# A change to a kernel

A Trainium2 kernel in raw Bass. Each change is traced through the code before it is run; then its result is given, and at the end why.

## The inputs

From the reference program:

~~~python
D_MODEL = 1024
BATCH = 1
SEQ = 256
DEPTH = 2
DEC_BATCH = 8
DEC_SEQ = 16
PAST_LEN = 256
CHUNK = 64
N_META = 16
HEAD_DIM = 64
N_HEADS_A = D_MODEL // (2 * HEAD_DIM)
N_HEADS_B = D_MODEL // (2 * HEAD_DIM)
N_KV_B = 2
GROUP_B = N_HEADS_B // N_KV_B
WINDOW = 128
WINDOW_CHUNKS = WINDOW // CHUNK
Q_BLOCK = 128
D_FF = 2816
N_EXPERTS = 8
TOP_K = 2
MOE_FF = 1408
EPS = 1e-6
NEG = -1e30
WIDTH_A = N_HEADS_A * HEAD_DIM
WIDTH_B = N_HEADS_B * HEAD_DIM
KV_WIDTH_B = N_KV_B * HEAD_DIM
OFF_QA = 0
OFF_KA = OFF_QA + WIDTH_A
OFF_VA = OFF_KA + WIDTH_A
OFF_FA = OFF_VA + WIDTH_A
OFF_QB = OFF_FA + N_HEADS_A
OFF_KB = OFF_QB + WIDTH_B
OFF_VB = OFF_KB + KV_WIDTH_B
IN_COLS = OFF_VB + KV_WIDTH_B
N_DENSE = (DEPTH + 1) // 2
N_MOE = DEPTH // 2
kernel_name = 'hybrid_fox_swa_stream_step'
_drawn_inputs = setup_inputs
def setup_inputs(seed: int = 0) -> dict:
    key = jax.random.key(seed)
    ks = jax.random.split(key, 28)
    f32 = jnp.float32
    def nrm(k, shape, scale=1.0):
        return jax.random.normal(k, shape, f32) * scale
    swa_rows = min(WINDOW, PAST_LEN)
    return {
        'x_prompt': nrm(ks[0], (BATCH, SEQ, D_MODEL)),
        'x_sample': nrm(ks[1], (DEC_BATCH, DEC_SEQ, D_MODEL)),
        'cache_fox_k': nrm(ks[2], (DEPTH, DEC_BATCH, PAST_LEN, N_HEADS_A, HEAD_DIM)),
        'cache_fox_v': nrm(ks[3], (DEPTH, DEC_BATCH, PAST_LEN, N_HEADS_A, HEAD_DIM)),
        'cache_fox_logf': jax.nn.log_sigmoid(2.0 + nrm(ks[4], (DEPTH, DEC_BATCH, PAST_LEN, N_HEADS_A))),
        'cache_swa_k': nrm(ks[5], (DEPTH, DEC_BATCH, swa_rows, N_KV_B, HEAD_DIM)),
        'cache_swa_v': nrm(ks[6], (DEPTH, DEC_BATCH, swa_rows, N_KV_B, HEAD_DIM)),
        'meta_tokens': nrm(ks[7], (N_META, D_MODEL)),
        'g_attn': 1.0 + nrm(ks[8], (DEPTH, D_MODEL), 0.05),
        'w_in': nrm(ks[9], (DEPTH, D_MODEL, IN_COLS), D_MODEL ** -0.5),
        'b_f': 2.0 + nrm(ks[10], (DEPTH, N_HEADS_A), 0.1),
        'qn_a': 1.0 + nrm(ks[11], (DEPTH, HEAD_DIM), 0.05),
        'kn_a': 1.0 + nrm(ks[12], (DEPTH, HEAD_DIM), 0.05),
        'qn_b': 1.0 + nrm(ks[13], (DEPTH, HEAD_DIM), 0.05),
        'kn_b': 1.0 + nrm(ks[14], (DEPTH, HEAD_DIM), 0.05),
        'sinks': nrm(ks[15], (DEPTH, N_HEADS_B)),
        'w_out': nrm(ks[16], (DEPTH, D_MODEL, D_MODEL), D_MODEL ** -0.5),
        'g_ffn': 1.0 + nrm(ks[17], (DEPTH, D_MODEL), 0.05),
        'w_gate': nrm(ks[18], (N_DENSE, D_MODEL, D_FF), D_MODEL ** -0.5),
        'w_up': nrm(ks[19], (N_DENSE, D_MODEL, D_FF), D_MODEL ** -0.5),
        'w_down': nrm(ks[20], (N_DENSE, D_FF, D_MODEL), D_FF ** -0.5),
        'w_router': nrm(ks[21], (N_MOE, D_MODEL, N_EXPERTS), D_MODEL ** -0.5),
        'b_router': nrm(ks[22], (N_MOE, N_EXPERTS), 0.01),
        'we_gate': nrm(ks[23], (N_MOE, N_EXPERTS, D_MODEL, MOE_FF), D_MODEL ** -0.5),
        'we_up': nrm(ks[24], (N_MOE, N_EXPERTS, D_MODEL, MOE_FF), D_MODEL ** -0.5),
        'we_down': nrm(ks[25], (N_MOE, N_EXPERTS, MOE_FF, D_MODEL), MOE_FF ** -0.5),
    }
def setup_inputs(seed=0):
    import zlib
    import numpy as np
    out = dict(_drawn_inputs(seed))
    spreads = {}
    factors = {'sinks': 2.748}
    for name, (base, spread) in spreads.items():
        noise = np.random.default_rng([zlib.crc32(name.encode()), seed]).standard_normal(out[name].shape)
        drawn = base * np.exp(spread * noise) if base else spread * noise
        out[name] = jnp.asarray(drawn.astype(out[name].dtype))
    for name, factor in factors.items():
        out[name] = (out[name] * factor).astype(out[name].dtype)
    return out
~~~

## The kernel

This version passes the check below. Parts that the changes do not touch are left out, as marked.

~~~python
from contextlib import ExitStack
import numpy as np
import concourse.bass as bass
from concourse import mybir
ALU = mybir.AluOpType
ACT = mybir.ActivationFunctionType
F32 = mybir.dt.float32
F32R = mybir.dt.float32r
U32 = mybir.dt.uint32
I32 = mybir.dt.int32
AX_X = mybir.AxisListType.X
P = 128
DEPTH = 2
D = 1024
KD = D // P
HD = 64
NMETA, SEQ = 16, 256
# ... lines 18 to 20 left out
T = TP + TSM
# ... lines 22 to 42 left out
NT = TM // P
# ... lines 44 to 58 left out
def shape_tables():
# ... lines 60 to 87 left out
    for j in range(NPAIR):
        lo, hi = -2.0 ** -(j + 1), -2.0 ** -(j + 5)
        negslope[:, j, 0] = lo
        negslope[:, j, 1] = hi
        negslope[:, j, 2] = np.where((p // 32) % 2 == 0, lo, hi)
        negslope[:, j, 3] = np.where(row_h == 0, lo, hi)
    bmask = (np.arange(TSM)[:, None] // TSEQ == np.arange(64)[None, :] // 2 % BS).astype(f)
    tri_strict = (p[:, None] < p[None, :]).astype(f)
    iota = np.broadcast_to(p[None, :], (P, P))
    first = np.broadcast_to((np.arange(E)[None, :] < np.arange(E)[:, None]).reshape(1, 64), (P, 64))
    tokid = (np.arange(NT) * P)[None, :] + p[:, None]
    parts = [("ident", ident), ("pm", pm), ("ones", np.ones((P, P))),
             ("mean", np.full((P, P), 1.0 / D)),
             ("negtri", negtri), ("newtri", newtri), ("cmask", cmask), ("mmask", mmask), ("smask", smask), ("dist", dist),
             ("negslope", negslope), ("bmask", bmask), ("tris", tri_strict), ("iota", iota), ("first", first),
             ("tokid", tokid), ("spare", TM + p)]
    off, cols, at = {}, [], 0
    for name, a in parts:
        a = np.asarray(a, f).reshape(P, -1)
        off[name] = (at, a.shape[1])
        cols.append(a)
        at += a.shape[1]
    return np.concatenate(cols, axis=1), off
_TABLES, TO = shape_tables()
NTAB = _TABLES.shape[1]
NTAB_ATT = TO["tris"][0]
NTAB_NORM = TO["negtri"][0]
def unit_plan():
    units = []
    for l in range(DEPTH):
        for pr in range(NPAIR):
            for kind in ("swa", "fox"):
                for s in range(2):
                    units.append(dict(l=l, kind=kind, pr=pr, what="sample", h2=0, s=s, rows=128,
                                      keys=384 if kind == "fox" else 256, d0=DS + 256 * s))
                units[-1]["last_sample"] = True
                if l < DEPTH - 1:
                    units.append(dict(l=l, kind=kind, pr=pr, what="meta", h2=0, q0=0, k0=0, rows=64, keys=NMETA, d0=DM,
                                      tiles=[(0, 0, NMETA)]))
# ... lines 127 to 132 stand in the diff
                    else:
                        units.append(dict(l=l, kind=kind, pr=pr, what="prompt", h2=h2, q0=144, k0=16, rows=128, keys=256,
                                          d0=DB, tiles=[(1, 0, P), (2, P, P)]))
                units[-1]["last"] = True
    g, of_kind = 0, dict(swa=0, fox=0)
    for n, u in enumerate(units):
        u["n"], u["g"], u["ki"] = n, g, of_kind[u["kind"]]
        of_kind[u["kind"]] += 1
        g += u.get("last", False)
# ... lines 142 to 147 stand in the diff
XNF = 4
CBODY = 6
LOOP0, LOOP1 = CBODY, 3 * CBODY
OUTS_PER_LAYER = 17
SQ_PER_LAYER = 2 * KD + NCOL
LAG = 4
VCOL, VHALF = H * HD + P + H, (H * HD + P + H) // 2
VWID, DWID, MGW = 2 * VCOL, FCH // 2 * P, KD // 2 * MB
WIDTH, AT = [], {}
for _l in range(DEPTH):
    AT["v", _l] = len(WIDTH)
    WIDTH += [VWID] * 4
    AT["col", _l] = len(WIDTH)
    WIDTH += [KD * P] * NCOL
    AT["wo", _l] = len(WIDTH)
    WIDTH += [KD * P] * KD
    if _l % 2 == 0:
        AT["gu"] = len(WIDTH)
        WIDTH += [KD * P] * (2 * FCH)
        AT["down"] = len(WIDTH)
        WIDTH += [DWID] * (2 * KD)
AT["moe"] = len(WIDTH)
MPRE = MRAW + SPL
MPER = 24
DOWN = [(0, 0), (2, 0), (0, 1), (1, 0), (1, 1), (2, 1), (3, 0), (3, 1)]
MWIDTH = [MGW] * 16 + [((MCH - MD0) if hf else MD0) * 256 for m, hf in DOWN]
WIDTH += MWIDTH + MWIDTH[:MPRE]
def build(nc, xT, params, w_vf, w_col, w_o, w_gu, w_d, w_egu, w_ed0, w_ed1, w_r, ck_fox, cv_fox, clf,
          ck_swa, cv_swa, tables, o_kfox, o_vfox, o_lf, o_kswa, o_vswa, o_y0, o_y1):
    with ExitStack() as ctx:
        def sb(name, shape, dt=F32):
            return ctx.enter_context(nc.sbuf_tensor(name, shape, dt))
        def sem(name):
            return ctx.enter_context(nc.semaphore(name))
        bank = [ctx.enter_context(nc.psum_tensor(f"bank{i}", [P, 512], F32)) for i in range(8)]
        c_rows = nc.dram_tensor("c_rows", [TM, D + E], F32).ap()
        nf_rows = nc.dram_tensor("nf_rows", [DEPTH, H, TP], F32).ap()
        nf_seqs = nc.dram_tensor("nf_seqs", [DEPTH, BS * H, 384], F32).ap()
        g_rows = nc.dram_tensor("g_rows", [TM, E], F32).ap()
# ... lines 187 to 191 left out
        def place(name, o, shape, dt=F32):
            n = int(np.prod(shape[1:]))
            assert o + n <= AREA, (name, o + n)
# ... lines 195 to 213 left out
        probT = sb("probT", [P, 3, 384])
# ... lines 215 to 219 left out
        aT, _ = place("aT", 0, [P, KD, T])
        (qk, qbd, v_tok, vb_tok, NFp, NFs, clf_sb, lbd, kc, vc, ksw, vsw, nf_pmt, osm) = ([None] * DEPTH for _ in range(14))
        for l in range(DEPTH):
# ... lines 223 to 225 left out
            v_tok[l], _o = place(f"v_tok{l}", _o, [P, 4, 512])
            vb_tok[l], _o = place(f"vb_tok{l}", _o, [P, 4, P])
# ... lines 228 to 248 left out
        ctk, _ = place("ctk", _o, [P, NT, D])
# ... lines 250 to 302 left out
        raw_copied, late_recip = sem("raw_copied"), sem("late_recip")
# ... lines 304 to 313 left out
        colroot_ready, colrecip_ready, col_done = sem("colroot_ready"), sem("colrecip_ready"), sem("col_done")
# ... lines 315 to 320 left out
        probT_done, probT_copied, av_done, y_copied = (sem(x) for x in (
            "probT_done", "probT_copied", "av_done", "y_copied"))
# ... lines 323 to 342 left out
        last_of_g = {u["g"]: u["n"] for u in UNITS if u.get("last")}
        last_sample_of_g = {u["g"]: u["n"] for u in UNITS if u.get("last_sample")}
        def pair_tile(g):
            return g % NG // 2 + (0 if g % 2 else NPAIR)
        after_sample = {u["n"]: u["g"] for u in UNITS if u.get("last_sample")}
        after_last = {u["n"]: u["g"] for u in UNITS if u.get("last")}
        def sink_col(u, t=None):
            x = 4 * u["pr"] + (2 if u["what"] == "meta" else 3 if u["what"] == "sample" else u["h2"])
# ... lines 351 to 381 left out
        def _(sp):
# ... lines 383 to 392 left out
            for l in range(DEPTH):
# ... lines 394 to 420 left out
                for m in range(RAW):
                    load(w_o[l, m], AT["wo", l] + m)
                sp.wait_ge(nf_stored, 32 * (l + 1))
                for pr in range(NPAIR):
                    prev = last_sample_of_g[max(l * NG + 2 * pr - 1, 0)]
                    if pr:
                        sp.wait_ge(scores_ready, prev + 1)
                        sp.dma_start(kc[l][:, :], ck_fox[l, pr]).then_inc(kc_loaded, 16)
                        sp.wait_ge(nf_added, UNITS[prev]["ki"] + 1)
                    for s in range(2):
                        rows = nf_seqs[l, 16 * pr + 8 * s:16 * pr + 8 * s + 8, :]
                        sp.dma_start(nf_smp[:, s, :], rows.unsqueeze(1).to_broadcast([8, TSEQ, 384])).then_inc(nfs_loaded, 16)
                    if pr:
                        sp.wait_ge(av_done, prev + 1)
                        sp.dma_start(vc[l][:, :], cv_fox[l, pr]).then_inc(vc_loaded, 16)
                        sp.wait_ge(nf_added, UNITS[last_of_g[l * NG + 2 * pr - 1]]["ki"] + 1)
                    sp.dma_start(nf_pmt[l][:, :], nf_rows[l, 2 * pr:2 * pr + 2, :].rearrange("(o h) t -> o (h t)", o=1)
                                 .to_broadcast([P, 2 * TP])).then_inc(nfp_loaded, 16)
                for m in range(RAW, KD):
                    load(w_o[l, m], AT["wo", l] + m)
# ... lines 441 to 451 left out
            def load_moe(src, m, it=None):
# ... lines 453 to 455 left out
                elif m < RAW:
# ... lines 457 to 465 left out
            sp.wait_ge(av_done, len(UNITS))
# ... lines 467 to 493 left out
        def _(pool):
# ... lines 495 to 503 left out
            for l in range(DEPTH):
# ... lines 505 to 513 left out
                for i, (t0, r) in enumerate(QT):
                    pool.dma_start(o_vfox[l, t0:t0 + r, :], v_tok[l][0:r, i, :]).then_inc(out_done, 16)
                    pool.dma_start(o_vswa[l, t0:t0 + r, :], vb_tok[l][0:r, i, :]).then_inc(out_done, 16)
# ... lines 517 to 525 left out
                def finish(x):
                    c = COLS[x]
                    pool.wait_ge(col_done, l * NCOL + x + 1)
                    if c < 4 or c > 8:
                        dst = qbd[l][:, c if c < 4 else c - 5, :].rearrange("p (b h q) -> p b h q", b=BS, h=2)
                        for h2 in range(2):
                            last = nc.gpsimd.tensor_copy(
                                dst[64 * h2:64 * h2 + 64, :, h2, :],
                                qk[l][64 * h2:64 * h2 + 64, c, TP:T].rearrange("p (b q) -> p b q", b=BS))
                        last.then_inc(qbd_ready, 1)
                    elif c < 8:
# ... lines 537 to 551 left out
                for j, u in enumerate(BY_LAYER[l]):
# ... lines 553 to 556 left out
                    elif j == 16:
# ... lines 558 to 618 left out
        def _(pe):
            mm = nc.tensor.matmul
            def mm3(out, aw, bw, start, stop):
                mm(out, aw[0], bw[0], start=start, stop=False)
                mm(out, aw[0], bw[1], start=False, stop=False)
                return mm(out, aw[1], bw[0], start=False, stop=stop)
            def keep_clock(b, p, n):
                pe.wait_ge(lo_ready, p + 1)
                for _ in range(n):
                    mm(bank[b][:, 0:T], WH[:, p % SPL, 0:P], WH[:, p % SPL, 0:T], start=True, stop=True)
# ... lines 629 to 642 left out
            def norm(l, w):
                pe.wait_ge(sq_used, l * SQ_PER_LAYER + (KD + NCOL) * w + KD)
                mm(bank[6][:, 0:T], mean, sqsum, start=True, stop=True).then_inc(mean_done, 1)
            def logits(k):
                pe.wait_ge(a_ready, k + 1)
                for i, (t0, r) in enumerate(TT):
                    last = mm(bank[3 + i][:, 0:E], aT[:, k, t0:t0 + r], wr[:, k, :], start=(k == 0), stop=(k == KD - 1))
                return last
            def scores(u):
                n, l, pr, rows, keys = u["n"], u["l"], u["pr"], u["rows"], u["keys"]
                S = bank[SB[n % 4]]
                fox = u["kind"] == "fox"
                qc, kk = (pr, 4 + pr) if fox else (9 + pr, 8)
                at = max(COLS.index(qc), COLS.index(kk))
                pe.wait_ge(col_done, l * NCOL + at + 1)
                if n >= 4:
                    pe.wait_ge(exp_ready, n - 3)
                if u["what"] == "prompt":
                    h0, q0, k0 = 64 * u["h2"], u["q0"], u["k0"]
                    last = mm(S[0:rows, 0:keys], qk[l][h0:h0 + 64, qc, q0:q0 + rows], qk[l][h0:h0 + 64, kk, k0:k0 + keys],
                              start=True, stop=True)
                elif u["what"] == "meta":
                    for h2 in range(2):
                        h0 = 64 * h2
                        last = mm(S[32 * h2:32 * h2 + 32, 0:keys], qk[l][h0:h0 + 64, qc, 0:32], qk[l][h0:h0 + 64, kk, 0:keys],
                                  start=True, stop=True)
                else:
                    s = u["s"]
                    past = PAST if fox else 128
                    d = pr if fox else 4 + pr
                    if fox:
                        pe.wait_ge(kc_loaded, 16 * (l * NPAIR + pr + 1))
                    else:
                        pe.wait_ge(swc_loaded, 32 * (l + 1))
                    pe.wait_ge(qbd_ready, l * 8 + sum(c < 4 or c > 8 for c in COLS[:COLS.index(qc) + 1]))
                    mm(S[:, past:past + P], qbd[l][:, d, 128 * s:128 * s + 128], qk[l][:, kk, TP:T], start=True, stop=True)
                    for b4 in range(4):
                        b = 4 * s + b4
                        keysT = kc[l][:, 256 * b:256 * b + 256] if fox else ksw[l][:, 128 * b:128 * b + 128]
                        last = mm(S[32 * b4:32 * b4 + 32, 0:past], qbd[l][:, d, 32 * b:32 * b + 32], keysT,
                                  start=True, stop=True, tile_position=(0, 32 * b4))
                last.then_inc(scores_ready, 1)
            def transposes(u, fill):
                n, rows, keys = u["n"], u["rows"], u["keys"]
                if n >= 2:
                    pe.wait_ge(probT_copied, n - 1)
                if fill:
                    keep_clock(2 if n % 2 else 3, AT["wo", u["l"]], fill)
                pe.wait_ge(norm_ready, n + 1)
                PT = bank[2 if n % 2 else 3]
                tiles = u["tiles"] if u["what"] != "sample" else [(None, c, P) for c in range(0, keys, P)]
                for i, (_, c, w) in enumerate(tiles):
                    last = nc.tensor.transpose(PT[0:w, P * i:P * i + rows], prob[0:rows, n % 4, c:c + w],
                                               ident[0:rows, 0:rows])
                last.then_inc(probT_done, 1)
            def av(u):
                n, l, pr, rows, keys = u["n"], u["l"], u["pr"], u["rows"], u["keys"]
                fox = u["kind"] == "fox"
                pe.wait_ge(probT_copied, n + 1)
                if u["g"] and u["g"] != UNITS[n - 1]["g"]:
                    pe.wait_ge(s_copied, u["g"])
                if u["g"] and UNITS[n - 1].get("last_sample"):
                    pe.wait_ge(y_copied, u["g"])
                pT = probT[:, n % 3, :]
                values = v_tok[l] if fox else vb_tok[l]
                c0 = 128 * pr if fox else 0
                if u["what"] != "sample":
                    for h2 in ((0, 1) if u["what"] == "meta" else (u["h2"],)):
                        h0, cols, x0 = 64 * h2, rows, 0
                        if u["what"] == "meta":
                            cols, x0 = NMETA, 32 * h2
                        for i, (t, _, w) in enumerate(u["tiles"]):
                            last = mm(bank[0][h0:h0 + 64, u["q0"]:u["q0"] + cols],
                                      values[0:w, t, c0 + h0:c0 + h0 + 64], pT[0:w, P * i + x0:P * i + x0 + cols],
                                      start=(i == 0), stop=(i == len(u["tiles"]) - 1))
                else:
                    s = u["s"]
                    nk = 3 if fox else 2
                    if fox:
                        pe.wait_ge(vc_loaded, 16 * (l * NPAIR + pr + 1))
                    mm(bank[1][:, 128 * s:128 * s + 128], pT[:, P * (nk - 1):P * nk], values[:, 3, c0:c0 + 128],
                       start=True, stop=False)
                    for i in range(nk - 1):
                        for b4 in range(4):
                            b = 4 * s + b4
                            vals = vc[l][:, (2 * b + i) * 128:(2 * b + i) * 128 + 128] if fox else vsw[l][:, 128 * b:128 * b + 128]
                            last = mm(bank[1][32 * b4:32 * b4 + 32, 128 * s:128 * s + 128],
# ... lines 730 to 735 stand in the diff
                    last = nc.tensor.transpose(bank[1][:, 256 + 128 * s:256 + 128 * s + 128], osm[l][:, 128 * s:128 * s + 128], ident)
                last.then_inc(osT_done, 1)
            pe.wait_ge(ones_ready, 1)
            for x in range(20):
                last = mm(bank[7][:, 0:T], WL[:, SPL - 1, 0:P], WL[:, SPL - 1, 0:T], start=True, stop=True)
            last.then_inc(clock_kept, 1)
            for l in range(DEPTH):
                if l == 0:
                    wh, wl = piece(0, 2)
                    for k in range(2):
                        if k:
                            split(0)
                        else:
                            pe.wait_ge(half_lo, 1)
                        act_split(0, k)
                        for x, (t0, r) in enumerate(QT):
                            t1 = max(t0, min(t0, T - P)) + P
                            for w, (c0, c1) in enumerate(((0, VHALF), (VHALF, VCOL))):
                                last = mm3(bank[x + 4 * w][:, 0:c1 - c0], act_parts(0, k, t0, t1),
                                           (wh[:, k, c0:c1], wl[:, k, c0:c1]), k == 0, False)
                    last.then_inc(piece_done, 1)
                for i in range(l == 0, 4):
                    p = AT["v", l] + i
                    split(p)
                    wh, wl = piece(p, 2)
                    act_split(2 * l, 2 * i)
                    act_split(2 * l, 2 * i + 1)
                    if l == 0 and i == 3:
                        pe.wait_ge(tab0_loaded, 16)
                        pe.wait_ge(tab_loaded, 16)
                    for x, (t0, r) in enumerate(QT):
                        t1 = max(t0, min(t0, T - P)) + P
                        for w, (c0, c1) in enumerate(((0, VHALF), (VHALF, VCOL))):
                            if l and i == 0 and w:
                                pe.wait_ge(h_added2, KD * l - 3 + x)
                            for k in range(2):
                                last = mm3(bank[x + 4 * w][:, 0:c1 - c0], act_parts(l, 2 * i + k, t0, t1),
                                           (wh[:, k, c0:c1], wl[:, k, c0:c1]), i + k == 0, i + k == 4)
                        if i == 3 and x == 0:
                            pe.wait_ge(sq_used, l * SQ_PER_LAYER + KD)
                            for y, (s0, _) in enumerate(QT):
                                col = mm(bank[0][:, 400 + E * y:400 + E * y + E], sqsum[:, s0:s0 + P], mean[:, 0:E], start=True, stop=True)
                            col.then_inc(mean_done, 1)
                    last.then_inc(piece_done, 1)
                def forget_sums():
                    pe.wait_ge(logf_ready, l + 1)
                    pe.wait_ge(va_copied, 4 * (l + 1))
                    for i, (t0, r) in enumerate(QT[:3]):
                        last = mm(bank[6][0:H, 0:TP], lf[0:r, i, :], negtri[0:r, TRI - t0:TRI - t0 + TP], start=(i == 0), stop=(i == 2))
                    last.then_inc(nf_done, 1)
                    pe.wait_ge(clf_loaded, 16 * (l + 1))
                    pe.wait_ge(lbd_ready, l + 1)
                    for c in range(2):
                        mm(bank[7][0:64, 0:PAST], clf_sb[l][:, c, :], negtri[:, TRI - P * c:TRI - P * c + PAST], start=(c == 0), stop=(c == 1))
                    for c in range(2):
                        mm(bank[7][0:64, PAST:384], clf_sb[l][:, c, :], negones, start=(c == 0), stop=False)
                    mm(bank[7][0:64, PAST:384], lbd[l][:, :], newtri, start=False, stop=True).then_inc(nf_done, 1)
                def head_mean(x):
                    i = l * SQ_PER_LAYER + KD + x
                    pe.wait_ge(sqe_ready, l * NCOL + x + 1)
                    if x >= 2:
                        pe.wait_ge(colroot_ready, l * NCOL + x - 1)
                    elif x == 0:
                        pe.wait_ge(vb_copied, 4 * (l + 1))
                    mm(bank[mean_bank(x)][:, 0:T], pm, sq[:, i % 2, :], start=True, stop=True).then_inc(sq_used, 1)
                units = BY_LAYER[l]
                NU, u0 = len(units), units[0]["n"]
                for x in range(NCOL):
                    if x == NCOL - 1:
                        pe.wait_ge(nf_copied, 2 * (l + 1))
                        scores(units[0])
                        scores(units[1])
                    if x < 4:
                        pe.wait_ge(va_copied, 4 * l + x + 1)
                    else:
                        pe.wait_ge(col_done, l * NCOL + x - 3)
                    all_features(l, bank[x % 4], AT["col", l] + x)
                    if x == 0:
                        pe.wait_ge(vb_copied, 4 * l + 3)
                        norm(l, 0)
                    if x:
                        head_mean(x - 1)
                    if x == XNF:
                        pe.wait_ge(em_ready, l + 1)
# ... lines 820 to 849 stand in the diff
                    if m >= 2:
                        pe.wait_ge(h_added, l * KD + m - 1)
                    all_features(l, bank[m % 2], AT["wo", l] + m, t0=0 if l < DEPTH - 1 else NMETA)
                    if m and l == DEPTH - 1:
                        logits(m - 1)
                if l % 2 == 0:
                    def chunk(c, it=None):
                        if c >= 2:
                            pe.wait_ge(us_ready, count(c - 1, it, CBODY))
                        for w in range(2):
                            if it is None and c == 0:
                                pe.wait_ge(h_added, (l + 1) * KD - 1 + w)
                            all_features(1, bank[2 * (c % 2) + w], AT["gu"] + 2 * c + w, it, 2 * CBODY,
                                         2 * l + 1 if it is None and c + w == 0 else None)
                            if it is None and c + w == 0:
                                norm(l, 1)
                    for c in range(LOOP0):
                        chunk(c)
                    with pe.Fori(0, (LOOP1 - LOOP0) // CBODY) as i:
                        for c in range(LOOP0, LOOP0 + CBODY):
                            chunk(c, i)
                    for c in range(LOOP1, FCH):
                        chunk(c)
                    for m in range(KD):
                        if m >= 4:
                            pe.wait_ge(h_added2, m - 3)
                        for hf in range(2):
                            p = AT["down"] + 2 * m + hf
                            split(p)
                            wh, wl = piece(p, FCH // 2)
                            for c in range(FCH // 2):
                                if m == 0 and c == 0:
                                    pe.wait_ge(hid_ready, FCH - 1 if hf else FCH // 2)
                                elif m == 0 and hf and c == FCH // 2 - 1:
                                    pe.wait_ge(hid_ready, FCH)
                                o = (hf * (FCH // 2) + c) * T
                                last = mm3(bank[4 + m % 4][:, 0:T], (wh[:, c, :], wl[:, c, :]),
                                           (hidH[:, o:o + T], hidL[:, o:o + T]),
                                           hf + c == 0, hf == 1 and c == FCH // 2 - 1)
                            last.then_inc(piece_done, 1)
            def mean_of(part, first):
                for i, (t0, r) in enumerate(TT):
                    last = mm(bank[SUMB[i]][:, 0:E], part[:, t0:t0 + r], mean[:, 0:E], start=first, stop=not first)
                return last
            def rows_of(i, hf):
# ... lines 895 to 897 left out
                elif i == 1:
                    pe.wait_ge(root_ready, 2 * DEPTH + NT - 1)
                elif i == 2:
# ... lines 901 to 917 left out
            for i in range(NT):
                for j in range(i + 1):
                    last = mm(bank[2][:, 64 + E * i:64 + E * i + E], tris if i == j else ones, mem[:, j, :], start=(j == 0), stop=(j == i))
            last.then_inc(pos_done, 1)
            for i in range(NT):
                last = mm(bank[3][0:1, 0:E], ones[:, 0:1], mem[:, i, :], start=(i == 0), stop=(i == NT - 1))
# ... lines 924 to 932 left out
            def find_slots(n, also=None):
                for e in range(E):
                    pe.wait_ge(oneh_ready, n + (e + 1))
                    F = bank[5][:, 0:2] if e == 0 else bank[3][:, 2 * e:2 * e + 2]
                    for i in range(NT):
                        last = mm(F, onehot[:, e % 2, P * i:P * i + P], slot_of[:, i, e, :], start=(i == 0), stop=(i == NT - 1))
# ... lines 939 to 941 left out
            def h_rows(x):
# ... lines 943 to 945 left out
                elif x == 4:
                    pe.wait_ge(sidx_ready, 2)
                elif x == 5:
# ... lines 949 to 955 left out
            keep_clock(4, AT["moe"], 12)
# ... lines 957 to 1018 left out
        def _(act):
# ... lines 1020 to 1024 left out
            def norm_square(l, w, k):
                if w:
                    act.wait_ge(h_added, l * KD + k + 1)
                elif l:
# ... lines 1029 to 1051 left out
            for l in range(DEPTH):
# ... lines 1053 to 1060 left out
                for i, (t0, r) in enumerate(QT):
                    A(v_tok[l][0:r, i, 0:VHALF], bank[i][0:r, 0:VHALF], ACT.Copy, scale=rsc[0:r, i, 0:1]).then_inc(va_copied, 1)
# ... lines 1063 to 1067 left out
                def head_root(x):
# ... lines 1069 to 1071 left out
                    A(rt[:, x % 2, :], bank[mean_bank(x)][:, 0:T], ACT.Sqrt).then_inc(colroot_ready, 1)
                for x in range(NCOL):
                    act.wait_ge(piece_done, AT["col", l] + x + 1)
                    square(l * SQ_PER_LAYER + KD + x, bank[x % 4][:, 0:T])
                    if x >= NCOL - 2:
                        A(qk[l][:, COLS[x], :], bank[x % 4][:, 0:T], ACT.Copy).then_inc(raw_copied, 1)
# ... lines 1078 to 1082 left out
                def exps(u):
# ... lines 1084 to 1088 left out
                    if u["kind"] == "swa":
# ... lines 1090 to 1092 left out
                def copy_T(u):
                    n, rows, keys = u["n"], u["rows"], u["keys"]
                    act.wait_ge(probT_done, n + 1)
                    if n >= 3:
                        act.wait_ge(av_done, n - 2)
                    PT = bank[2 if n % 2 else 3]
                    if keys < P:
                        last = A(probT[0:keys, n % 3, 0:rows], PT[0:keys, 0:rows], ACT.Copy)
                    else:
                        w = -(-keys // P) * P
                        last = A(probT[:, n % 3, 0:w], PT[:, 0:w], ACT.Copy)
                    last.then_inc(probT_copied, 1)
                def copy_samples(g):
                    act.wait_ge(av_done, last_sample_of_g[g] + 1)
                    A(osm[l][:, :], bank[1][:, 0:256], ACT.Copy).then_inc(osm_copied, 1)
                def take_samples(g):
                    act.wait_ge(osT_done, g + 1)
                    smp = bank[1][:, 256:512].rearrange("p (b h q) -> p b h q", b=BS, h=2)
                    for h2 in range(2):
                        last = A(aH[l][64 * h2:64 * h2 + 64, pair_tile(g), TP:T].rearrange("p (b q) -> p b q", b=BS),
                                 smp[64 * h2:64 * h2 + 64, :, h2, :], ACT.Copy)
                    last.then_inc(sH_ready, 1)
                def take_prompt(g):
                    act.wait_ge(av_done, last_of_g[g] + 1)
                    t0 = 0 if l < DEPTH - 1 else NMETA
                    A(aH[l][:, pair_tile(g), t0:TP], bank[0][:, t0:TP], ACT.Copy).then_inc(yH_ready, 1)
                units = BY_LAYER[l]
                NU, u0 = len(units), units[0]["n"]
                for i in range(NU + LAG + 2):
                    if i == 2:
                        split_high(AT["col", l] + NCOL - 1 + SPL)
                    if LAG <= i < NU + LAG:
                        copy_T(units[i - LAG])
                    if i < NU:
                        exps(units[i])
                    for ago, of, do in ((LAG + 2, after_sample, copy_samples), (LAG + 4, after_sample, take_samples),
                                        (LAG + 1, after_last, take_prompt)):
                        if i >= ago and u0 + i - ago in of:
                            do(of[u0 + i - ago])
                if l == DEPTH - 1:
                    A(rtc[:, 0, 0:1], eps_col[:, 0:1], ACT.Sqrt)
                for m in range(KD):
                    if AT["wo", l] + m + SPL < len(WIDTH):
                        split_high(AT["wo", l] + m + SPL)
# ... lines 1137 to 1245 left out
        def _(dve):
# ... lines 1247 to 1270 left out
            for l in range(DEPTH):
# ... lines 1272 to 1285 left out
                for i, (t0, r) in enumerate(QT):
# ... lines 1287 to 1289 left out
                    V.tensor_scalar(v_tok[l][0:r, i, VHALF:], bank[4 + i][0:r, 0:rest], by, None, ALU.mult)
                    V.tensor_scalar(vb_tok[l][0:r, i, :], bank[4 + i][0:r, rest:rest + P], by, None, ALU.mult).then_inc(vb_copied, 1)
# ... lines 1292 to 1301 left out
                def column(x):
# ... lines 1303 to 1310 left out
                    dve.wait_ge(colroot_ready, i + 1)
# ... lines 1312 to 1315 left out
                    V.scalar_tensor_tensor(qk[l][:, c, :], bank[x % 4][:, 0:T], g, rs[:, x % 2, :],
                                           ALU.mult, ALU.mult).then_inc(col_done, 1)
                def late_column(x, half):
                    t0, t1 = half * (T // 2), (half + 1) * (T // 2)
                    if half == 0:
                        dve.wait_ge(colroot_ready, l * NCOL + x + 1)
                        dve.wait_ge(raw_copied, 2 * l + x - (NCOL - 3))
# ... lines 1323 to 1332 left out
                    if half:
                        last.then_inc(col_done, 1)
# ... lines 1335 to 1343 left out
                def add_bias(u):
# ... lines 1345 to 1347 left out
                    if u["kind"] == "fox":
                        if u["what"] == "meta":
                            dve.wait_ge(nfp_loaded, 16 * (u["l"] * NPAIR + u["pr"] + 1))
# ... lines 1351 to 1354 left out
                        if u["what"] == "prompt":
                            dve.wait_ge(nfp_loaded, 16 * (u["l"] * NPAIR + u["pr"] + 1))
                            nf = nf_pmt[l][0:rows, u["h2"] * TP:u["h2"] * TP + keys]
                        else:
                            dve.wait_ge(nfs_loaded, 32 * (u["l"] * NPAIR + u["pr"] + 1))
                            nf = nf_smp[:, u["s"], :]
                        V.tensor_tensor(S[0:rows, 0:keys], S[0:rows, 0:keys], nf, ALU.add).then_inc(nf_added, 1)
                    else:
                        col = 2 if u["what"] == "meta" else 3 if u["what"] == "sample" else u["h2"]
                        V.scalar_tensor_tensor(S[0:rows, 0:keys], dist[0:rows, u["d0"]:u["d0"] + keys],
                                               negslope[0:rows, u["pr"], col:col + 1], S[0:rows, 0:keys],
                                               ALU.mult, ALU.add).then_inc(biased, 1)
                def add_mask(u):
# ... lines 1368 to 1371 left out
                    m = dict(prompt=cmask, meta=mmask[0:rows, :], sample=smask[:, u.get("s", 0), :])[u["what"]]
                    V.tensor_tensor(S[0:rows, keys - w:keys], S[0:rows, keys - w:keys], m, ALU.add).then_inc(biased, 1)
                def row_max(u):
# ... lines 1375 to 1377 left out
                    if u["kind"] == "fox":
# ... lines 1379 to 1393 left out
                def reciprocal(u):
                    n, rows = u["n"], u["rows"]
                    x = 8 if u["kind"] == "fox" else 20
                    if u["kind"] == "fox":
# ... lines 1398 to 1402 left out
                def take_samples(g):
                    dve.wait_ge(sH_ready, g + 1)
                    smp = bank[1][:, 256:512].rearrange("p (b h q) -> p b h q", b=BS, h=2)
                    for h2 in range(2):
                        hs = slice(64 * h2, 64 * h2 + 64)
                        last = V.tensor_tensor(aL[l][hs, pair_tile(g), TP:T].rearrange("p (b q) -> p b q", b=BS), smp[hs, :, h2, :],
# ... lines 1409 to 1411 left out
                def take_prompt(g):
                    dve.wait_ge(yH_ready, g + 1)
                    t0 = 0 if l < DEPTH - 1 else NMETA
                    V.tensor_tensor(aL[l][:, pair_tile(g), t0:TP], bank[0][:, t0:TP], aH[l][:, pair_tile(g), t0:TP].bitcast(F32),
                                    ALU.subtract).then_inc(y_copied, 1)
                units = BY_LAYER[l]
                NU, u0 = len(units), units[0]["n"]
                for i in range(NU + LAG + 2):
                    new, old = (units[i] if i < NU else None), (units[i - 2] if 2 <= i < NU + 2 else None)
# ... lines 1421 to 1424 left out
                    if new:
                        add_bias(new)
                    if old and old["kind"] == "swa":
                        add_sink(old)
                    if old and old["kind"] == "fox":
                        reciprocal(old)
                    if new and new["kind"] == "fox":
                        add_mask(new)
                    if new:
                        row_max(new)
                    if old and old["kind"] == "swa":
                        reciprocal(old)
                    if new and new["kind"] == "swa":
                        max_with_sink(new)
                    for ago, of, do in ((LAG + 5, after_sample, take_samples), (LAG + 1, after_last, take_prompt)):
                        if i >= ago and u0 + i - ago in of:
                            do(of[u0 + i - ago])
                if l == DEPTH - 1:
                    dve.wait_ge(out_done, 16 * DEPTH * OUTS_PER_LAYER)
                for m in range(KD):
                    p = AT["wo", l] + m
# ... lines 1446 to 1501 left out
            steps = [0]
            def step(ins):
                steps[0] += 1
                ins.then_inc(route, 1)
                dve.wait_ge(route, steps[0])
# ... lines 1507 to 1515 left out
            steps[0] = NT
# ... lines 1517 to 1636 left out
def kernel(**inputs):
# ... lines 1638 to 1641 left out
    def tiles(w):
# ... lines 1643 to 1645 left out
    params, vf, col, wo = [], [], [], []
    p = np.arange(P)
    sinks = x["sinks"]
    for l in range(DEPTH):
# ... lines 1650 to 1652 left out
        vf.append(np.stack([tiles(w648[2 * P * i:2 * P * i + 2 * P]) for i in range(4)]))
        pair_cols = [np.r_[HD * j:HD * j + HD, HD * (4 + j):HD * (4 + j) + HD] for j in range(NPAIR)]
        heads = [tiles(q_a[:, P * i:P * i + P]) for i in range(4)] + [tiles(k_a[:, P * i:P * i + P]) for i in range(4)]
        heads += [tiles(k_b)] + [tiles(q_b[:, pc]) for pc in pair_cols]
        col.append(np.stack([heads[i] for i in COLS]))
        rows = np.concatenate([np.arange(A)] + [A + pc for pc in pair_cols])
        w_o = x["w_out"][l][rows]
        wo.append(np.stack([tiles(w_o[:, P * m:P * m + P]) for m in range(KD)]))
# ... lines 1661 to 1668 left out
        params.append(np.concatenate(cols, axis=1))
    gu = np.stack([tiles(x[n][0][:, P * i:P * i + P]) for i in range(FCH) for n in ("w_gate", "w_up")])
    wd = np.stack([tiles(x["w_down"][0][FF // 2 * hf:FF // 2 * (hf + 1), P * m:P * m + P]) for m in range(KD)
# ... lines 1672 to 1682 left out
    arrays = {
        "xT": c(tok.T.reshape(KD, P, T).transpose(1, 0, 2)), "params": np.stack(params),
        "w_vf": np.stack(vf), "w_col": np.stack(col), "w_o": np.stack(wo), "w_gu": gu, "w_d": wd,
        "w_egu": egu, "w_ed0": ed0, "w_ed1": ed1, "w_r": tiles(x["w_router"][0]),
# ... lines 1687 to 1690 left out
    for name, a in arrays.items():
        arrays[name] = c(a)
        args[name] = nc.dram_tensor(name, a.shape, mybir.dt.from_np(a.dtype), kind="ExternalInput").ap()
    outs = {"o_kfox": (DEPTH, NPAIR, P, T), "o_vfox": (DEPTH, T, A), "o_lf": (DEPTH, T, H), "o_kswa": (DEPTH, P, T),
            "o_vswa": (DEPTH, T, P), "o_y0": (TM + P, D // 2), "o_y1": (TM + P, D // 2)}
    for name, shape in outs.items():
        args[name] = nc.dram_tensor(name, shape, F32, kind="ExternalOutput").ap()
# ... lines 1698 to 1706 left out
    def prompt(a):
# ... lines 1708 to 1710 left out
    return (c(y[:SEQ][None]), c(y[SEQ:].reshape(BS, TSEQ, D)), prompt(kf), prompt(vf_o), prompt(lf),
            c(ks[:, None, TP - W:TP]), c(vs[:, None, TP - W:TP]), sample(kf), sample(vf_o), sample(lf),
            sample(ks), sample(vs))
~~~

## The check

Each version is built for the chip and then run in the instruction-level simulator with its race detector on. The run must end, and the outputs must be finite and agree with the reference within bounds. A version can fail by a data race, a semaphore race, a deadlock, NaN or inf, wrong values, a read of memory that it has not written, or a refusal by the build. The simulator fills memory that was never written with NaN and refuses most reads of bytes that still belong to an earlier tile. The race detector takes semaphore waits and drains, with what follows from them, as order. Queue order serves between TensorE's matmuls and transposes, except in the row-tile case below; on another engine it does not order a compute instruction's write after an earlier compute instruction's read, whatever the distance. It also counts as data races, when nothing orders them, two engines on one PSUM bank and 32-partition quadrant, reads included; two matmuls from different row tiles of one tiling mode into one bank and quadrant; and two Pool instructions in which different Q7 cores both read or both write the same 16 partitions, the cores being counted from each operand's start partition. A wait on an engine's compute instruction covers its earlier compute instructions. Most reads of SBUF or PSUM bytes last written under another tensor's name are refused, padding included.

## Change 1, to the kernel above

~~~diff
--- before.py
+++ after.py
@@ -127,6 +127,7 @@
                 for h2 in range(2):
                     units.append(dict(l=l, kind=kind, pr=pr, what="prompt", h2=h2, q0=16, k0=0, rows=128, keys=144, d0=DA,
                                       tiles=[(1, 16, P), (0, 0, NMETA)]))
+                for h2 in range(2):
                     if kind == "fox":
                         units.append(dict(l=l, kind=kind, pr=pr, what="prompt", h2=h2, q0=144, k0=0, rows=128, keys=TP,
                                           tiles=[(1, 16, P), (2, 144, P), (0, 0, NMETA)]))
@@ -142,6 +143,14 @@
     return units
 UNITS = unit_plan()
 BY_LAYER = [[u for u in UNITS if u["l"] == l] for l in range(DEPTH)]
+def pairs_of(units):
+    out = []
+    for u in units:
+        if out and u["what"] == out[-1][0]["what"] and u["what"] != "meta" and len(out[-1]) < 2:
+            out[-1].append(u)
+        else:
+            out.append([u])
+    return out
 NG = 2 * NPAIR
 NCOL = NPAIR * 3 + 1
 COLS = [8, 9, 0, 4, 10, 1, 5, 11, 2, 6, 12, 3, 7]
@@ -730,6 +739,23 @@
                                       pT[:, P * i + 32 * b4:P * i + 32 * b4 + 32], vals,
                                       start=False, stop=(i == nk - 2), tile_position=(0, 32 * b4))
                 last.then_inc(av_done, 1)
+            def av_heads(us):
+                n, l, pr = us[1]["n"], us[1]["l"], us[1]["pr"]
+                fox = us[1]["kind"] == "fox"
+                pe.wait_ge(probT_copied, n + 1)
+                if UNITS[n - 2].get("last_sample"):
+                    pe.wait_ge(y_copied, us[1]["g"])
+                values = v_tok[l] if fox else vb_tok[l]
+                nt = len(us[1]["tiles"])
+                for i in range(nt):
+                    for u in us:
+                        h0, rows = 64 * u["h2"], u["rows"]
+                        t, _, w = u["tiles"][i]
+                        c = (128 * pr if fox else 0) + h0
+                        last = mm(bank[0][h0:h0 + 64, u["q0"]:u["q0"] + rows], values[0:w, t, c:c + 64],
+                                  probT[0:w, u["n"] % 3, P * i:P * i + rows], start=(i == 0), stop=(i == nt - 1))
+                        if i == nt - 1:
+                            last.then_inc(av_done, 1)
             def samples_T(g):
                 pe.wait_ge(osm_copied, g + 1)
                 for s in range(2):
@@ -820,30 +846,47 @@
                         forget_sums()
                 if l == 0:
                     pe.wait_ge(tab2_loaded, 32)
-                for i in range(2, NU + LAG + 1):
-                    if i == 2:
-                        pe.wait_ge(colroot_ready, l * NCOL + NCOL - 2)
-                    elif i == 3:
-                        pe.wait_ge(colroot_ready, l * NCOL + NCOL - 1)
-                    elif i == LAG:
-                        pe.wait_ge(raw_copied, 2 * l + 1)
-                        keep_clock(3, AT["wo", l], 20)
-                    elif i == LAG + 1:
-                        pe.wait_ge(col_done, l * NCOL + NCOL - 2)
-                        pe.wait_ge(colroot_ready, (l + 1) * NCOL)
-                    elif i == LAG + 3:
-                        pe.wait_ge(raw_copied, 2 * l + 2)
-                    if i < NU:
-                        scores(units[i])
-                    if i == 2:
-                        pe.wait_ge(col_done, l * NCOL + NCOL - 3)
-                        head_mean(NCOL - 1)
-                    if LAG <= i < NU + LAG:
-                        transposes(units[i - LAG], 4 if LAG < i <= 3 * LAG else 0)
-                    if i >= LAG + 1:
-                        av(units[i - LAG - 1])
-                    if u0 + i - LAG - 3 in after_sample and i >= LAG + 3:
-                        samples_T(after_sample[u0 + i - LAG - 3])
+                steps = pairs_of(units)
+                turned, valued, due = 0, 0, []
+                for k in range(1, len(steps) + 5):
+                    new = steps[k] if k < len(steps) else []
+                    for u in new:
+                        i = u["n"] - u0
+                        if i == 2:
+                            pe.wait_ge(colroot_ready, l * NCOL + NCOL - 2)
+                        elif i == 3:
+                            pe.wait_ge(colroot_ready, l * NCOL + NCOL - 1)
+                        scores(u)
+                        if i == 2:
+                            pe.wait_ge(col_done, l * NCOL + NCOL - 3)
+                            head_mean(NCOL - 1)
+                    upto = new[-1]["n"] - u0 - LAG + 1 if new else min(turned + 2, NU)
+                    ready = turned
+                    while turned < upto:
+                        if turned == 0:
+                            pe.wait_ge(raw_copied, 2 * l + 1)
+                            keep_clock(3, AT["wo", l], 20)
+                        elif turned == 1:
+                            pe.wait_ge(col_done, l * NCOL + NCOL - 2)
+                        transposes(units[turned], 4 if 0 < turned <= 2 * LAG else 0)
+                        turned += 1
+                    for g in due:
+                        samples_T(g)
+                    due = []
+                    while valued < len(steps) and steps[valued][-1]["n"] - u0 < ready:
+                        us = steps[valued]
+                        if valued == 0:
+                            pe.wait_ge(colroot_ready, (l + 1) * NCOL)
+                            pe.wait_ge(raw_copied, 2 * l + 2)
+                        if us[0]["what"] == "prompt":
+                            av_heads(us)
+                        else:
+                            for u in us:
+                                av(u)
+                        if us[-1]["n"] in after_sample:
+                            due.append(after_sample[us[-1]["n"]])
+                        valued += 1
+                assert turned == NU and valued == len(steps) and not due
                 pe.wait_ge(y_copied, (l + 1) * NG)
                 pe.wait_ge(s_copied, (l + 1) * NG)
                 for m in range(KD):
~~~

### Trace

Step 1, hunks in order.
- `unit_plan`: prompt units of a group go from A0,B0,A1,B1 to A0,A1,B0,B1 (A: q0=16, B: q0=144). This renumbers `n`, and with it slots n%4 and n%3, banks SB[n%4] and banks 2/3.
- `pairs_of`: splits a layer's units into steps of one or two.
- `av_heads`: both heads of a prompt pair, matmuls interleaved, into bank 0. It reads `probT` slots and uses `probT_copied`, `y_copied`, `av_done`.
- PE unit loop: a walk over steps replaces the walk over units. Moved waits: `colroot_ready`, `raw_copied`, `col_done`. Order changes among scores, transposes, av and `samples_T`.

Step 2, unit order. Layer 0 has 7 units a group: samples 0,1, meta 2, A 3,4, B 5,6, next samples 7,8; 56 in all. Layer 1 has 6 a group: 0,1 / 2,3 / 4,5; 48 in all. `units[-1]["last"] = True` still falls on B with h2=1, so `last_of_g` and the `ki` counts keep their numbers. Is anything tied to the old head order? `add_bias` takes `u["h2"] * TP`, scores takes `64 * u["h2"]`, and swa takes `u["h2"]` for its column: each unit carries its own index. SP's waits on units go by `last_sample_of_g` and `last_of_g`, both unmoved, and by the total `len(UNITS)`. No mismatch.

Step 3, pairing. `u["what"] == out[-1][0]["what"]` with length below 2 gives [0,1],[2],[3,4],[5,6] in layer 0 and [0,1],[2,3],[4,5] in layer 1. Does a pair straddle groups? B is followed by "sample", so no. Could an A pair with a B? The A list is full at two. There are 32 and 24 steps.

Step 4, `av_heads` and the accumulation bits. Head 0 writes bank 0 partitions 0:64, head 1 writes 64:128. Both groups are open at once, each starting with `start=(i == 0)`. Does the second start clear the first's bits? The Trainium skill's PSUM page gives the clear as the bank times the written 32-partition quadrants; heads use quadrants 0-1 and 2-3, so neither touches the other. Within one head, A completes before B starts, and a clear leaves the data of columns 16:144 alone. Contractions are 128 or 16 rows, all starting at partition 0, so no two matmuls start in different row tiles. Values `c = 128*pr + h0` and tile index `P * i` match `av`.

Step 5, waits of `av_heads`. `probT_copied` n+1 with n the second unit covers both slots. Is slot reuse safe? `copy_T(n)` waits `av_done` n-2, meaning unit n-3 is finished; increments come in unit order, head 0 first. A pair needs two slots of three, so it fits. Bank 0 after `take_prompt`: in layer 0 meta's `av` sees `UNITS[n - 1].get("last_sample")` and waits `y_copied` g. In layer 1 the first bank 0 writer is the A pair, with `UNITS[n - 2]` the last sample, so it waits `y_copied` g itself. For B, n-2 is A0 or A1's predecessor inside the prompt units, already past that wait. The `s_copied` wait belongs to bank 1 and stays in `av` for samples.

Step 6, moved start-up waits. `col_done` NCOL-3 = 10 means column 9 (bank 1) is drained just before `head_mean(12)`; the old `colroot_ready` (l+1)*NCOL stood before the first `av`, which writes bank 1. `mean_bank` is left out; could that wait have guarded scores(5) instead? scores(1) already used that S bank before `head_mean(12)`, and scores(5) waits for unit 1's exp, so a mean bank equal to it would have overwritten live scores in the old code. Bank 1 fits, and the wait now stands at `valued == 0`, before the first av. `raw_copied` 2l+2 (column 12, bank 0) precedes every bank 0 write. `raw_copied` 2l+1 (column 11, bank 3) precedes `keep_clock(3,...)` and transpose 0. `col_done` NCOL-2 (column 10, bank 2) precedes transpose 1 and its fill. The fill count, units 1 to 8, is the old range.

Step 7, deadlock, layer 0 first trips.
- k=1: scores 2, `head_mean`.
- k=2: scores 3,4; `upto` 1; transpose 0.
- k=3: scores 5,6; transposes 1,2; ready 1, no av.
- k=4: scores 7,8 need exps 3,4; ACT reaches exps(4) after `copy_T(0)`, fed at k=2. Transposes 3,4 need copies of 1,2 (ACT trips 5,6), which need no av. Their norms need DVE trips 5,6, so scores 6. Then av 0,1,2; due=[0].
- k=5: scores 9; transpose 5 needs `copy_T(3)`, which needs `av_done` 1: given. `samples_T(0)` needs `copy_samples` at ACT trip 7, which needs `av_done` 2 and exps(7): given. Then av 3,4.
- k=6: scores 10,11; transposes 6,7 need `copy_T(5)` in trip 9, with `av_done` 3.

Step 8, the middle. k=7: scores 12,13 need exps 9; transpose 9 needs `copy_T(7)` at the head of trip 11, before that trip's `take_prompt`; then av 5,6. k=8: transposes 10,11 need trips 12,13, past `take_prompt(0)`, which needs `av_done` 7: issued at k=7. av 7,8 needs `s_copied` 1 (DVE trip 10); av 9 needs `y_copied` 1 (DVE trip 11). The pattern repeats every 7 units.
Layer 1: k=2 transposes 0,1; k=3 transposes 2,3, av 0,1; k=4 transposes 4,5, `samples_T`, av 2,3; k=5 transposes 6,7 (`copy_T(5)` needs unit 2's av, given), av 4,5; k=6 transpose 9 needs trip 11, past `take_prompt` in trip 10, which needs av 5, issued at k=5. No cycle.

Step 9, the tail. Layer 0 at k=31 has turned 52. k=32: 54, av of 49-51; copies 50,51 need `av_done` 48,49, given. k=33: 56, `samples_T(7)`, av 52,53. k=34: av 54,55. The assert holds: 56, 32, empty. Layer 1: 44, 46, 48, last av at k=26. No ACT or DVE trip count changes.

Step 10, remaining neighbours. `samples_T` writes bank 1 columns 256:512 after `osm_copied`, and the next samples' av waits `s_copied`. Scores A0 and A1 now stand back to back in different row tiles, in SB[n%4] of consecutive units. The line with SB's values is left out, but four entries with the `exp_ready` n-3 wait were already live together. `copy_T` for keys 144 or 272 reads whole tiles of banks 2/3, partitions 16 up included; columns 0:T of those banks were filled by the column matmuls of `all_features`, so the surplus is finite, and av reads only `[0:w]`. Pool's `finish` placements are left out; scores move at most about one unit earlier relative to transposes, and Pool's units need scores, exp and reciprocals no more than two units on.

Step 11, weighing. No fault was followed to a failure. The riskiest new access is the pair of open groups in bank 0; separate quadrants through `bank[0][h0:h0 + 64, ...]` close it. Next is the moved `colroot_ready` wait, closed at `valued == 0`. Leftover doubt lies in unseen Pool and ACT lines. The forecast is a pass.

Verdict before the run: it passes the check (chance of passing: 87 in 100).

### Result

The version passed the check. It also gave the right result on a Trainium2 chip.

## Why change 1 passed

A near version deadlocked:

~~~text
DeadlockException: Deadlock detected!
simulate(): machine quiescent with 19 timeline(s) still parked — deadlock:
  core 0 I-1142: parked on SemWait { wait: SyncWait { sync_type: semaphore, id: 166, ant_name: Some("sq_ready"), wait_mode: sem_ge_imm, wait_value: Some(23), wait_reg: None }, receive_overhead_ns: 8 }
  core 0 I-198: parked on SemWait { wait: SyncWait { sync_type: semaphore, id: 113, ant_name: Some("lo_ready"), wait_mode: sem_ge_imm, wait_value: Some(21), wait_reg: None }, receive_overhead_ns: 0 }
[cut]
~~~

From that version to this one:

~~~diff
--- before.py
+++ after.py
@@ -849,5 +849,5 @@
                 steps = pairs_of(units)
                 turned, valued, due = 0, 0, []
-                for k in range(1, len(steps) + 4):
+                for k in range(1, len(steps) + 5):
                     new = steps[k] if k < len(steps) else []
                     for u in new:
@@ -861,5 +861,5 @@
                             pe.wait_ge(col_done, l * NCOL + NCOL - 3)
                             head_mean(NCOL - 1)
-                    upto = new[-1]["n"] - u0 - LAG + 1 if new else NU
+                    upto = new[-1]["n"] - u0 - LAG + 1 if new else min(turned + 2, NU)
                     ready = turned
                     while turned < upto:
@@ -887,4 +887,5 @@
                             due.append(after_sample[us[-1]["n"]])
                         valued += 1
+                assert turned == NU and valued == len(steps) and not due
                 pe.wait_ge(y_copied, (l + 1) * NG)
                 pe.wait_ge(s_copied, (l + 1) * NG)
~~~

The riskiest place is the end of the PE walk, where transposes precede `av` within a trip. Code sets the rule: `transposes` waits `probT_copied` n-1, `copy_T` waits `av_done` n-2, and PE issues in program order.

In layer 0, the last trip with new scores, k=31, leaves 52 units transposed and `av` issued for units 0 to 48, so `av_done` can reach 49. The near version then took `upto` as `NU`, asking for transposes 52 to 55 before more `av`. Transpose 54 needs `probT_copied` 53, hence `copy_T(52)`, which needs `av_done` 50, hence `av(49)`, placed behind that transpose on the same queue: a cycle.

The passing line `min(turned + 2, NU)` stops at 54. Transposes 52 and 53 need only copies 50 and 51, which need `av_done` 48 and 49; then `av` of 49, 50 and 51 runs and releases the rest.

The printed part of the message shows I-1142 on `sq_ready` 23 and I-198 on `lo_ready` 21, likely engines downstream. If `sq_ready` counts every square, which the left-out lines would show, 23 exceeds layer 0's 8 + 13 squares before the FFN norm; 21 is `w_o` piece 3. Both then fit a stall in layer 0's unit loop. The PE wait, by the count above on `probT_copied` 53, is not in the printed part.

The interleaved heads are safe because `h0:h0 + 64` puts them in separate quadrants, and the PSUM page limits a start's clear to the quadrants written.

The trace in hindsight. Step 9 decided it: the recount of 52, 54 and 56 with copies 50 and 51 against `av_done` 48 and 49 is exactly the place where the near version stuck. Steps 7 and 8 close the earlier trips; their counts recompute. Step 5 is false in "For B, n-2 is A0 or A1's predecessor": `us[1]` is B1, so n-2 is A1 (6-2=4 in the first group); the conclusion stands. Step 6 rested on the left-out `mean_bank` and Step 10 on the left-out SB values and Pool placements; the pass settles these for the simulator, and the chip run gave the right result.

To carry over. When a software-pipelined PE loop is regrouped, recount its drain trips: each batch of transposes issued ahead of `av` must need only copies whose slot releases come from `av` already issued.
